# A change to a kernel

A Trainium2 kernel in raw Bass. Each change is traced through the code before it is run; then its result is given, and at the end why.

## The inputs

From the reference program:

~~~python
D_MODEL = 1024
BATCH = 1
SEQ = 128
DEPTH = 2
DEC_BATCH = 1
DEC_SEQ = 128
PAST_LEN = 128
GRID_W = 64
BR_WIDTH = 512
N_BRANCH = 3
RET_HEADS = 4
RET_DK = BR_WIDTH // RET_HEADS
RET_DV = BR_WIDTH // RET_HEADS
RET_CHUNK = 128
NA_HEADS = 4
NA_HD = BR_WIDTH // NA_HEADS
NA_ROWS = 8
NA_COLS = 16
NA_QBLOCK = 16
NA_KBLOCK = 32
CTX_QBLOCK = 128
HG_HEADS = 4
HG_DK = BR_WIDTH // HG_HEADS
HG_DV = BR_WIDTH // HG_HEADS
HG_CHUNK = 32
ROPE_BASE = 10000.0
D_FF = 2816
N_EXPERTS = 8
TOP_K = 2
N_DENSE = (DEPTH + 1) // 2
N_MOE = DEPTH // 2
N_MOD = 6
EPS = 1e-6
F_MIN = 1e-30
NEG_INF = -1e30
D_IN = 12 * BR_WIDTH + N_BRANCH * D_MODEL
SPLITS = [BR_WIDTH * i for i in range(1, 13)]
F32 = jnp.float32
kernel_name = 'hybrid_prefix_diffusion_trunk_step'
_drawn_inputs = setup_inputs
def setup_inputs(seed: int = 0) -> dict:
    key = jax.random.key(seed)
    ks = jax.random.split(key, 24)
    D, W = D_MODEL, BR_WIDTH
    def n(k, shape, s):
        return s * jax.random.normal(k, shape, F32)
    hh = jnp.arange(RET_HEADS, dtype=F32)
    gamma_logit = jnp.log1p(-(2.0 ** (-5.0 - hh))) + (5.0 + hh) * jnp.log(2.0)
    return {
        'x_prompt': n(ks[0], (BATCH, SEQ, D), 1.0),
        'x_sample': n(ks[1], (DEC_BATCH, DEC_SEQ, D), 1.0),
        'c': n(ks[2], (DEC_BATCH, D), 1.0),
        'cache_na_k': n(ks[3], (DEC_BATCH, DEPTH, PAST_LEN, NA_HEADS, NA_HD), 1.0),
        'cache_na_v': n(ks[4], (DEC_BATCH, DEPTH, PAST_LEN, NA_HEADS, NA_HD), 1.0),
        'state_ret': n(ks[5], (DEC_BATCH, DEPTH, 2, RET_HEADS, RET_DK, RET_DV), 1.0),
        'state_hgrn': n(ks[6], (DEC_BATCH, DEPTH, 2, HG_HEADS, HG_DK, HG_DV), 0.5),
        'c_ctx': n(ks[7], (D,), 1.0),
        'w_mod': n(ks[8], (DEPTH, D, N_MOD * D), 0.5 * D ** -0.5),
        'b_mod': n(ks[9], (DEPTH, N_MOD * D), 0.02),
        'norm_g': 1.0 + n(ks[10], (DEPTH, 4, D), 0.02),
        'w_in': n(ks[11], (DEPTH, D, D_IN), D ** -0.5),
        'ret_decay': gamma_logit + n(ks[12], (DEPTH, 2, RET_HEADS), 0.1),
        'na_rpb': n(ks[13], (DEPTH, NA_HEADS, 2 * NA_ROWS - 1, 2 * NA_COLS - 1), 0.1),
        'hg_lb': n(ks[14], (DEPTH, 2, HG_HEADS * HG_DK), 0.1),
        'hg_norm': 1.0 + n(ks[15], (DEPTH, HG_HEADS * HG_DV), 0.02),
        'w_br': n(ks[16], (DEPTH, N_BRANCH, W, D), W ** -0.5),
        'w_o': n(ks[17], (DEPTH, D, D), D ** -0.5),
        'w_ffn_gu': n(ks[18], (N_DENSE, D, 2 * D_FF), D ** -0.5),
        'w_ffn_down': n(ks[19], (N_DENSE, D_FF, D), D_FF ** -0.5),
        'w_router': n(ks[20], (N_MOE, D, N_EXPERTS), D ** -0.5),
        'w_exp_gu': n(ks[21], (N_MOE, N_EXPERTS, D, 2 * D_FF), D ** -0.5),
        'w_exp_down': n(ks[22], (N_MOE, N_EXPERTS, D_FF, D), D_FF ** -0.5),
    }
def setup_inputs(seed=0):
    import zlib
    import numpy as np
    out = dict(_drawn_inputs(seed))
    spreads = {}
    factors = {}
    for name, (base, spread) in spreads.items():
        noise = np.random.default_rng([zlib.crc32(name.encode()), seed]).standard_normal(out[name].shape)
        drawn = base * np.exp(spread * noise) if base else spread * noise
        out[name] = jnp.asarray(drawn.astype(out[name].dtype))
    for name, factor in factors.items():
        out[name] = (out[name] * factor).astype(out[name].dtype)
    return out
~~~

## The kernel

This version passes the check below. Parts that the changes do not touch are left out, as marked.

~~~python
from contextlib import ExitStack
import numpy as np
import concourse.bass as bass
from concourse import mybir
F32 = mybir.dt.float32
R32 = mybir.dt.float32r
I32 = mybir.dt.int32
U32 = mybir.dt.uint32
ALU = mybir.AluOpType
ACT = mybir.ActivationFunctionType
AX_X = mybir.AxisListType.X
P = 128
D = 1024
KD = D // P
# ... lines 15 to 17 left out
L = 2
# ... lines 19 to 22 left out
NMOD = 48
NWIN = 18
GRID_W, NA_COLS = 64, 16
EPS, F_MIN = 1e-6, 1e-30
SLOTS = 3
SLAB = KD * 2 * FS + 2 * D
# ... lines 29 to 31 left out
CONST_W = {"ident": P, "cos": HD, "sin": HD, "above": P, "below": P, "mask_above": P, "mask_below": P,
           "ramp_up": P, "ramp_down": P, "window": P, "iota": 2 * P, "half": 2, "age": 2, "before": P, "ones": P}
CONST_AT = {}
_at = 0
for _k, _n in CONST_W.items():
    CONST_AT[_k] = _at
    _at += _n
NCONST = _at
BR_AFTER = {13: 0, 15: 1, 17: 2}
# ... lines 41 to 61 stand in the diff
STEP = {key[0:1] + key[2:]: c for c, key in enumerate(MIX_SLABS[0])}
def ring_plan():
    uses, before, at, plan = [0] * SLOTS, [None] * SLOTS, 0, {}
    for l in range(L):
        todo = layer_slabs(l)
        if l == 0:
            todo += [("ffn", 0, i) for i in range(NFS)] + [("skip", 0, 1)]
        for key in todo:
            s = at % SLOTS
            at += 1
            if key[0] != "skip":
                plan[key] = (s, uses[s], before[s])
                uses[s] += key[0] != "ffn"
                before[s] = key
    assert at % SLOTS == 0
    return plan, before
def program(nc, x, c_t, b_mod_t, norm_t, lb_t, decay, hgn, rpb, cache_kt, cache_v, s_ret, s_hg, router, consts, levels,
            w_mod, w_in, w_br, w_o, w_ff, y, new_k, new_v, new_ret, new_hg):
    plan, before0 = ring_plan()
    per_expert = [len(range(s, NFS, SLOTS)) for s in range(SLOTS)]
    with ExitStack() as ctx:
        def sb(name, width, dt=F32):
            return ctx.enter_context(nc.sbuf_tensor(name, [P, width], dt))[:, :]
        def sem(name):
            return ctx.enter_context(nc.semaphore(name))
        def shared(whole, parts):
            with ExitStack() as first:
                a = [first.enter_context(nc.sbuf_tensor(n, [P, w], F32))[:, :] for n, w in whole]
            return a, [sb(n, w, R32) for n, w in parts]
        rings = [shared([(f"ring{s}", SLAB)], [(f"ring_lo{s}", SLAB)]) for s in range(SLOTS)]
        ring, ring_lo = [r[0][0] for r in rings], [r[1][0] for r in rings]
        x_sb = sb("x_sb", 2 * D).rearrange("p (g c) -> p g c", g=2)
        gkt = "p (g k t) -> p g k t"
        h_hi, h_lo = (sb(n, 2 * D, R32).rearrange(gkt, g=2, k=KD) for n in ("h_hi", "h_lo"))
# ... lines 96 to 99 left out
        h32 = wide.rearrange(gkt, g=2, k=KD)
# ... lines 101 to 114 left out
        (u,), (_, act_hi, act_lo, _) = shared([("u", 11 * D)], [("u_head", 2 * D), ("act_hi", W), ("act_lo", W), ("u_tail", 8 * D)])
# ... lines 116 to 134 left out
        br_ = sb("br", 2 * D)
        br = br_.rearrange("p (b g c) -> p b g c", b=2, g=2)
# ... lines 137 to 149 left out
        rout_w = sb("rout_w", KD * E).rearrange("p (k e) -> p k e", k=KD)
        cond = sb("cond", KD * 2).rearrange("p (k g) -> p k g", k=KD)
        bm = sb("bm", L * NMOD).rearrange("p (l n) -> p l n", l=L)
        ng = sb("ng", L * 4 * KD).rearrange("p (l n k) -> p l n k", l=L, n=4)
        modc = sb("modc", NMOD * 2).rearrange("p (m k g) -> p m k g", m=6, k=KD)
        mod_raw = sb("mod_raw", L * NMOD * 2)
        lbr = sb("lbr", L * 8).rearrange("p (l n) -> p l n", l=L)
        lbw = sb("lbw", 6 * 8).rearrange("p (n c) -> p n c", n=6)
        lb = sb("lb", L * 8).rearrange("p (l n) -> p l n", l=L)
        olb = sb("olb", L * 8).rearrange("p (l n) -> p l n", l=L)
        dec = sb("dec", L * 8)
        lgw = sb("lgw", 2 * L * 8).rearrange("p (n c) -> p n c", n=2)
        lg = sb("lg", L * 8).rearrange("p (l d h) -> p l d h", l=L, d=2)
        kd = sb("kd", L * 8).rearrange("p (l d h) -> p l d h", l=L, d=2)
# ... lines 164 to 184 left out
        ps = ctx.enter_context(nc.psum_tensor("ps", [P, 8, 512], F32))
# ... lines 186 to 190 left out
        slab_in = [sem(f"slab_in{s}") for s in range(SLOTS)]
        part_in = [[sem(f"part{p}_in{s}") for s in range(SLOTS)] for p in range(NPART)]
# ... lines 193 to 203 left out
        dve_step = sem("dve_step")
        act_step = sem("act_step")
        pool_step = sem("pool_step")
        lbexp_ready = sem("lbexp_ready")
        lbsub_ready = sem("lbsub_ready")
        decabs_ready = sem("decabs_ready")
        declog_ready = sem("declog_ready")
        lg_ready = sem("lg_ready")
        kdx_ready = sem("kdx_ready")
# ... lines 213 to 219 stand in the diff
        ms_ready = sem("ms_ready")
        rs_ready = sem("rs_ready")
        xn_ready = sem("xn_ready")
        xt_done = sem("xt_done")
        ht_dve = sem("ht_dve")
# ... lines 225 to 325 left out
        def released(key):
            kind, l, i = key
            return {"mod": (mod_done, NSLAB_MOD * l + i + 1), "win": (win_done, NWIN * l + i + 1),
                    "br": (pr_done, 6 * l + 2 * i + 2), "wo": (wo_done, 2 * l + i + 1),
                    "ffn": (down_done, i + 1)}[kind]
        def input_count(l, n, g):
            return 4 * l + n + g + 1
        def mix_unit(l, m):
            return MIX_SLABS[l][m // 2], m % 2, (MIX_UNITS * l + m) % SLOTS, MIX_UNITS * l + m
        def mix_used(l, m):
            key, half, _, count = mix_unit(l, m)
            return released(key) if half else (mix_half, count // 2 + 1)
        part_used = (gua_done, gu_done, down_done)
        def part_loaded(p, e, i):
# ... lines 340 to 346 stand in the diff
                    sp.wait_ge(*released(before))
                if key[0] == "ffn":
                    if before[0] == "ffn":
                        load_parts(0, key[2], before[2] + 1)
                    else:
                        load_parts(0, key[2], None, 0, NPART - 1)
                        if key[2] == SLOTS - 1:
                            last_parts(0, 0)
# ... lines 355 to 361 stand in the diff
                for i in range(SLOTS):
                    load_parts(n, i, None, NPART - 1, NPART)
            def load_parts(n, i, used, first=0, end=NPART):
                for p in range(first, end):
                    if used is not None:
                        sp.wait_ge(part_used[p], used)
# ... lines 368 to 374 stand in the diff
                    for i in range(NFS):
                        load(("ffn", 0, i))
            for s in range(SLOTS):
                sp.wait_ge(*released(before0[s]))
                load_parts(1, s, None, 0, NPART - 1)
            last_parts(1, 1)
            def rest_of(e):
                for i in range(SLOTS, NFS):
                    load_parts(e + 1, i, e * NFS + (NFS + i - SLOTS + 1))
            with sp.Fori(0, E - 1) as e:
                rest_of(e)
                for s in range(SLOTS):
                    load_parts(e + 2, s, e * NFS + (NFS + max(i for i in range(NFS) if i % SLOTS == s) + 1))
            rest_of(E - 1)
            for q in (s_kout, s_vout, s_srout, s_shout):
                sp.wait_ge(q, 16 * L)
            sp.wait_ge(s_yout, 16)
        @block.gpsimd
        def _(pool):
            for dst, src in ((con, consts), (cond, c_t), (bm, b_mod_t), (ng, norm_t), (lbr, lb_t), (dec, decay),
                             (rout_w, router), (level_mask, levels)):
                pool.dma_start(dst, src).then_inc(s_const, 16)
            pool.dma_start(x_sb, x).then_inc(s_x, 16)
            def power(out, in_, done, n):
                pool.tensor_tensor(out, in_, con_("half")[:, 0:1].broadcast_to([P, n]), ALU.pow).then_inc(done, 1)
            for l in range(L):
# ... lines 401 to 417 left out
                pool.wait_ge(win_read, NWIN * l + 2)
# ... lines 419 to 425 left out
                pool.wait_ge(win_read, NWIN * l + 6)
                pool.dma_start(new_k[l], stage[:, 1, 0, :]).then_inc(s_kout, 16)
                pool.wait_ge(win_read, NWIN * l + 7)
# ... lines 429 to 440 left out
            pool.wait_ge(x_new, 2 * L)
            pool.dma_start(y, x_sb).then_inc(s_yout, 16)
        @block.scalar
        def _(act):
            A = nc.scalar.activation
# ... lines 446 to 453 left out
            A(cond, cond, ACT.Silu).then_inc(cond_ready, 1)
            act.wait_ge(lbsub_ready, 1)
            A(lbw[:, 1:3, :], lbw[:, 1:3, :], ACT.Exp).then_inc(lbexp_ready, 1)
            act.wait_ge(decabs_ready, 1)
            link(A(lgw[:, 0, :], lgw[:, 0, :], ACT.Exp, scale=-1.0))
            A(lgw[:, 0, :], lgw[:, 0, :], ACT.Ln, bias=con_("ones")[:, 0:1]).then_inc(declog_ready, 1)
            act.wait_ge(kdx_ready, 1)
            A(kd, kd, ACT.Exp).then_inc(kdexp_ready, 1)
            def squares_x(l, n):
# ... lines 463 to 466 left out
                for g in range(2):
                    ins = A(xn[:, g, :], x_sb[:, g, :], ACT.Square, accum_out=ss[:, g:g + 1])
                ins.then_inc(sq_ready, 1)
            def turn_read(l, n):
                w = 4 * l + 2 * (n == 2)
                for g in range(2):
                    act.wait_ge(xt_done, w + g + 1)
                    for k in range(4, KD):
                        m = 0 if n == 0 else 3
                        ins = A(h32[:, g, k, :], ps[:, 5 + 2 * g, (k - 4) * P:(k - 3) * P], ACT.Identity,
                                scale=modc[:, m + 1, k, g:g + 1], bias=modc[:, m, k, g:g + 1])
                    ins.then_inc(ht_act, 1)
            def post_norm(l, n, src):
                for g in range(2):
                    ins = A(xn[:, g, :], src[g], ACT.Square, accum_out=ss[:, g:g + 1])
# ... lines 482 to 494 left out
            def panel(l, j):
                act.wait_ge(win_done, NWIN * l + j + 1)
# ... lines 497 to 527 left out
                for g in range(2):
                    ins = A(dst[g], ps[:, 2 * (j % 2) + g, :], func)
                ins.then_inc(win_read, 1)
            def input_hi(l, n):
                for g in range(2):
                    act.wait_ge(ht_dve, 4 * l + n + g + 1)
                    act.wait_ge(ht_act, 4 * l + n + g + 1)
                    A(h_hi[:, g], h32[:, g], ACT.Copy).then_inc(h_hi_ready, 1)
            def mix_split(l, m):
                if m >= MIX_UNITS:
                    return
                key, half, b, count = mix_unit(l, m)
                s, u, _ = plan[key]
                act.wait_ge(slab_in[s], 16 * (u + 1))
                if m >= SLOTS:
                    act.wait_ge(*mix_used(l, m - SLOTS))
                elif l:
                    act.wait_ge(down_done, NFS)
                A(m_hi[b], ring[s][:, half * UNIT:(half + 1) * UNIT], ACT.Copy).then_inc(mix_hi, 1)
            def branch_hi(l, n, bank):
                act.wait_ge(brt_done, 3 * l + n + 1)
                A(bt_hi.rearrange("p g k t -> p g (k t)"), ps[:, bank:bank + 2, :], ACT.Copy).then_inc(brt_hi, 1)
            def split(p, e, i, count):
# ... lines 551 to 553 left out
                A(w_hi[p], ring[i % SLOTS][:, p * UNIT:(p + 1) * UNIT], ACT.Copy).then_inc(hi_ready[p], 1)
            def ffn(tiles, e, last, first=False):
                base = e * NFS
                for i in range(NFS):
# ... lines 558 to 561 left out
                    if not (i == 0 and first):
                        act.wait_ge(act_ready, base + i)
                    A(act_s[:, 0:tiles, :], ps[:, 4:4 + tiles, 0:FS], ACT.Silu).then_inc(sil_ready, 1)
# ... lines 565 to 567 left out
                    A(act_hi[:, 0:tiles].rearrange("p t j m -> p t (j m)"), ps[:, 6:6 + tiles, 0:FS], ACT.Copy)\
                        .then_inc(acth_ready, 1)
                    split(2, e, i, None if i == 0 and first else base + i)
# ... lines 571 to 576 left out
            def expert(e, last):
                base = e * NFS + NFS
                act.wait_ge(gather_done, e + 1)
                for b in range(2):
                    A(h_hi[:, 0, 4 * b:4 * b + 4, :].rearrange("p k m -> p (k m)"), ps[:, 4 + b, :], ACT.Copy)\
                        .then_inc(gather_read_act, 1)
                rows_out = e_out[:, bass.ds(e * D, D)].rearrange("p (b c) -> p b c", b=2)
                def read_sums():
                    act.wait_ge(down_done, base + NFS)
                    A(rows_out, ps[:, 0:2, :], ACT.Copy).then_inc(acc_read, 1)
                n = act.value_load(count[0:1, bass.ds(e, 1)])
                with act.If(n > P):
                    act.wait_ge(over_gather_done, e + 1)
                    A(h_hi[:, 1].rearrange("p (b k) m -> p b (k m)", b=2), ps[:, 4:6, :], ACT.Copy)
                    A(weighT[:, 0], ps[:, 6, 0:2 * P].rearrange("p (g m) -> p g m", g=2), ACT.Copy).then_inc(over_read_act, 1)
                    ffn(2, e + 1, last)
                    read_sums()
                    A(pair(over_out), ps[:, 2:4, :], ACT.Copy).then_inc(over_acc_read, 1)
                with act.Else():
                    act.sem_inc(over_read_act, 1)
                    act.sem_inc(over_acc_read, 1)
                    ffn(1, e + 1, last)
                    read_sums()
            for l in range(L):
# ... lines 601 to 604 left out
                for d in range(2):
                    for h in range(H):
                        A(ratt[:, d, h, :], con_(("above", "below")[d]), ACT.Exp, scale=lg[:, l, d, h:h + 1])
                        ins = A(q_dec[:, d, h, :], con_(("ramp_up", "ramp_down")[d]), ACT.Exp,
                                scale=lg[:, l, d, h:h + 1])
                ins.then_inc(exps_ready, 1)
                if l:
                    mix_split(l, 0)
                act.wait_ge(mod_ready, l + 1)
                turn_read(l, 0)
                input_hi(l, 0)
# ... lines 616 to 626 stand in the diff
                    mix_split(l, 2 * c + 4)
                    if j in BR_AFTER and j < NWIN - 1:
                        mix_split(l, 2 * c + 5)
                        mix_split(l, 2 * c + 6)
                    if j == 12:
                        branch_hi(l, 0, 4)
                    if j == 14:
                        branch_hi(l, 1, 4)
                    if j == 6:
# ... lines 636 to 638 left out
                        A(state_out.rearrange("p (b c) -> p b c", b=2), ps[:, 4:6, :], ACT.Copy).then_inc(rst_read, 1)
# ... lines 640 to 643 left out
                    if j in (9, 10):
# ... lines 645 to 647 left out
                        A(dst, ps[:, 6:8, :], ACT.Sigmoid).then_inc(t_read_act, 1)
                act.wait_ge(ho_done, l + 1)
                for g in range(2):
                    for h in range(H):
                        ins = A(f_pre[:, (4 * g + h) * HD:(4 * g + h + 1) * HD], ps[:, 6 + g, h * HD:(h + 1) * HD], ACT.Square,
# ... lines 653 to 655 left out
                A(q_lev.rearrange("p (b c) -> p b c", b=2), ps[:, 4:6, :], ACT.Copy).then_inc(ks_read, 1)
                act.wait_ge(hst_done, l + 1)
                act.wait_ge(s_srout, 16 * (l + 1))
                A(state_out.rearrange("p (b c) -> p b c", b=2), ps[:, 4:6, :], ACT.Copy).then_inc(hst_read, 1)
# ... lines 660 to 662 left out
                for g in range(2):
                    act.wait_ge(mt_done, 2 * l + g + 1)
                    A(h_hi[:, g].rearrange("p (b k) t -> p b (k t)", b=2), ps[:, 4 + 2 * g:6 + 2 * g, :], ACT.Copy)\
# ... lines 666 to 672 left out
                if l == 0:
                    act.wait_ge(mod_rest, 1)
# ... lines 675 to 677 left out
                if l == 0:
                    input_hi(0, 2)
                    ffn(2, 0, True, True)
                    act.wait_ge(down_done, NFS)
                    post_norm(l, 3, [ps[:, 2 * g:2 * g + 2, :].rearrange("p b c -> p (b c)") for g in range(2)])
                else:
                    act.wait_ge(rdiff_ready, 1)
                    A(rw[:, :, 1:2], rw[:, :, 1:2], ACT.Exp).then_inc(rexp_ready, 1)
                    act.wait_ge(place_ready, 1)
                    act.sem_inc(acc_read, 1)
                    with act.Fori(0, E - 1) as e:
                        expert(e, False)
                    expert(E - 1, True)
                    for e in range(E):
                        act.wait_ge(weigh_done, e + 1)
                        A(weighT[:, e % 2], ps[:, 4 + e % 2, 0:2 * P].rearrange("p (g m) -> p g m", g=2), ACT.Copy)\
                            .then_inc(weigh_read, 1)
                    act.wait_ge(y_ready, 1)
                    post_norm(l, 3, [ff_y[:, g, :] for g in range(2)])
# ... lines 697 to 712 stand in the diff
                    pe.wait_ge(xn_ready, w + g + 1)
                    for k in range(KD):
                        ins = nc.tensor.transpose(ps[:, 4 + 2 * g + k // 4, (k % 4) * P:(k % 4 + 1) * P],
                                                  xn[:, g, k * P:(k + 1) * P], ident)
                    ins.then_inc(xt_done, 1)
            def product(out, a_hi, a_lo, b_hi, b_lo, start, stop):
                mm(out, a_hi, b_lo, start=start, stop=False, skip_group_check=True)
                mm(out, a_lo, b_hi, start=False, stop=False, skip_group_check=True)
                return mm(out, a_hi, b_hi, start=False, stop=stop, skip_group_check=True)
            def unit(l, step, half, blocks):
                key, half, b, count = mix_unit(l, 2 * step + half)
                pe.wait_ge(mix_lo, count + 1)
                pe.wait_ge(mix_hi, count + 1)
                lo = ring_lo[plan[key][0]][:, half * UNIT:(half + 1) * UNIT]
                return [v.rearrange("p (k c) -> p k c", k=blocks) for v in (m_hi[b], lo)]
            def panel(l, j):
                if j >= 2:
# ... lines 730 to 747 stand in the diff
                    ins.then_inc((mix_half, win_done)[half], 1)
            def turn_panel(l, q):
                pe.wait_ge(win_read, NWIN * l + STAGED[q] + 1)
                if q < 2:
                    pe.wait_ge(rope_ready, 2 * l + q + 1)
# ... lines 753 to 756 left out
                for g in range(2):
                    src = rope[:, 0, :] if (q < 2 and g == 1) else stage[:, q % 2, g, :]
                    for h in range(H):
                        ins = nc.tensor.transpose(ps[:, 6 + g, h * P:(h + 1) * P], src[:, h * HD:(h + 1) * HD], ident)
                ins.then_inc(t_done, 1)
            def turn_heads(l, n, src, bank):
                pe.wait_ge(br_ready, 3 * l + n + 1)
                for g in range(2):
                    for h in range(H):
                        ins = nc.tensor.transpose(ps[:, bank + g, h * P:(h + 1) * P], src[:, g, h * HD:(h + 1) * HD], ident)
                ins.then_inc(brt_done, 1)
            def level(l, v):
# ... lines 769 to 774 left out
                for u in range(8):
                    ins = mm(ps[:, 6 + u // 4, (u % 4) * P:(u % 4 + 1) * P], k_lev[:, u * P:(u + 1) * P],
                             q[:, u * P:(u + 1) * P], start=True, stop=True)
                ins.then_inc(lev_done, 1)
            def project(l, n):
                pe.wait_ge(brt_read, 3 * l + n + 1)
                pe.wait_ge(brt_hi, 3 * l + n + 1)
                pe.wait_ge(win_read, NWIN * l + 14 + 2 * n)
                for part in range(2):
                    hi, lo = unit(l, STEP["br", n], part, 2)
                    for half in range(2):
                        cols = slice(half * 512, (half + 1) * 512)
                        for g in range(2):
                            for k in range(2):
                                ins = product(ps[:, 2 * half + g, :], bt_hi[:, g, 2 * part + k, :], bt_lo[:, g, 2 * part + k, :],
# ... lines 790 to 794 left out
            def turn_merged(l):
                pe.wait_ge(merged_ready, l + 1)
                pe.wait_ge(hst_read, l + 1)
                for g in range(2):
                    for k in range(KD):
# ... lines 800 to 802 left out
            def output(l):
# ... lines 804 to 806 left out
                for half in range(2):
                    for part in range(2):
                        hi, lo = unit(l, STEP["wo", half], part, 4)
                        for g in range(2):
                            for k in range(4):
                                ins = product(ps[:, 2 * g + half, :], h_hi[:, g, 4 * part + k, :], h_lo[:, g, 4 * part + k, :],
                                              hi[:, k, :], lo[:, k, :], part == 0 and k == 0, part == 1 and k == 3)
                        ins.then_inc((mix_half, wo_done)[part], 1)
            def gate_rows(l, n, m):
                if l == 0 and n == 0:
                    pe.wait_ge(mod_rest, 1)
# ... lines 818 to 822 left out
                for g in range(2):
                    for k in range(KD):
                        col = modc[:, m, k, g:g + 1].broadcast_to([P, P])
                        ins = mm(ps[:, 4 + 2 * g + k // 4, (k % 4) * P:(k % 4 + 1) * P], col, ident, start=True, stop=True)
                ins.then_inc(gb_done, 1)
            def ffn(tiles, base, acc_wait):
                for i in range(NFS + 1):
# ... lines 830 to 836 left out
                    if i < NFS:
                        for p, done in ((0, gua_done), (1, gu_done)):
                            pe.wait_ge(lo_ready[p], base + (i + 1))
                            pe.wait_ge(hi_ready[p], base + (i + 1))
                            blocks = [v.rearrange("p (k c) -> p k c", k=4)
                                      for v in (w_hi[p], ring_lo[i % SLOTS][:, p * UNIT:(p + 1) * UNIT])]
                            for t in range(tiles):
                                for k in range(4):
                                    ins = product(ps[:, 4 + t, :], h_hi[:, t, 4 * p + k, :], h_lo[:, t, 4 * p + k, :],
                                                  blocks[0][:, k, :], blocks[1][:, k, :], p == 0 and k == 0, p == 1 and k == 3)
                            ins.then_inc(done, 1)
                    if i:
                        blocks = [v.rearrange("p (j c) -> p j c", j=2)
                                  for v in (w_hi[2], ring_lo[(i - 1) % SLOTS][:, 2 * UNIT:3 * UNIT])]
# ... lines 851 to 870 left out
            def expert(e, base):
# ... lines 872 to 878 left out
                with pe.If(n > P):
# ... lines 880 to 886 left out
                    ffn(2, base, acc_wait)
# ... lines 888 to 894 left out
                with pe.Else():
                    pe.sem_inc(over_gather_done, 1)
                    pe.sem_inc(over_sum_done, 1)
                    ffn(1, base, acc_wait)
            def pieces(l, j):
                if j in (1, 2, 5, 6, 8, 9, 10):
                    turn_panel(l, (1, 2, 5, 6, 8, 9, 10).index(j))
                if j == 3:
                    pe.wait_ge(t_read_dve, 5 * l + 2)
                    for g in range(2):
                        for h in range(H):
                            ins = mm(ps[:, 4 + g, h * P:(h + 1) * P], rkT[:, g, h, :], rqT[:, g, h, :], start=True, stop=True)
                    ins.then_inc(ratt_done, 1)
                if j == 4:
# ... lines 909 to 911 left out
                    pe.wait_ge(win_read, NWIN * l + 3)
                    for g in range(2):
                        for h in range(H):
                            out = ps[:, 4 + g, h * HD:(h + 1) * HD]
                            ins = mm(out, ratt[:, g, h, :], rv_hi[:, g, h * HD:(h + 1) * HD], start=True, stop=(g == 0))
                            if g:
                                mm(out, qdec[:, 0, h, :], state0[:, 0, h, :], start=False, stop=False)
                                ins = mm(out, qdec[:, 1, h, :], state0[:, 1, h, :], start=False, stop=True)
                    ins.then_inc(ro_done, 1)
                if j == 6:
                    pe.wait_ge(ro_read, l + 1)
                    pe.wait_ge(kdec_ready, l + 1)
                    for d in range(2):
                        for h in range(H):
                            ins = mm(ps[:, 4 + d, h * HD:(h + 1) * HD], kdec[:, d, h * HD:(h + 1) * HD],
                                     rv_hi[:, 0, h * HD:(h + 1) * HD], start=True, stop=True)
                    ins.then_inc(rst_done, 1)
                if j == 7:
# ... lines 930 to 932 left out
                    for s, keys in ((0, nkT[:, 1]), (1, ckT)):
                        for h in range(H):
                            ins = mm(ps[:, 4 + s, h * P:(h + 1) * P], nqT[:, 1, h, :], keys[:, h, :], start=True, stop=True)
                    ins.then_inc(na1_done, 1)
                if j == 8:
                    pe.wait_ge(na1_read, l + 1)
                    for h in range(H):
                        ins = mm(ps[:, 4, h * P:(h + 1) * P], nqT[:, 0, h, :], nkT[:, 0, h, :], start=True, stop=True)
# ... lines 941 to 954 left out
                if j == 11:
                    pe.wait_ge(pt0_read, l + 1)
                    for h in range(H):
                        hc = slice(h * HD, (h + 1) * HD)
                        mm(ps[:, 4, hc], pT0[:, h, :], nv[:, 0, hc], start=True, stop=True)
                    for h in range(H):
                        hc = slice(h * HD, (h + 1) * HD)
                        mm(ps[:, 5, hc], pT1[:, 0, h, :], nv[:, 1, hc], start=True, stop=False)
                        ins = mm(ps[:, 5, hc], pT1[:, 1, h, :], cv[:, hc], start=False, stop=True)
                    ins.then_inc(pv_done, 1)
                    level(l, 0)
                if j == 12:
                    pe.wait_ge(br_ready, 3 * l + 2)
                    turn_heads(l, 0, br[:, 0], 4)
# ... lines 969 to 971 left out
                if j == 14:
                    turn_heads(l, 1, br[:, 1], 4)
# ... lines 974 to 979 left out
            def recurrence_out(l):
# ... lines 981 to 983 left out
                for g in range(2):
                    for h in range(H):
                        hc = slice(h * HD, (h + 1) * HD)
                        u = 4 * g + h
                        ins = mm(ps[:, 6 + g, hc], hatt[:, u * P:(u + 1) * P], rv_hi[:, g, hc], start=True, stop=(g == 0))
                        if g:
                            mm(ps[:, 7, hc], q_lev[:, hc], state0[:, 0, h, :], start=False, stop=False)
                            ins = mm(ps[:, 7, hc], q_lev[:, W + h * HD:W + (h + 1) * HD], state0[:, 1, h, :],
# ... lines 992 to 1000 left out
                for d in range(2):
                    for h in range(H):
                        hc = slice(h * HD, (h + 1) * HD)
                        ins = mm(ps[:, 4 + d, hc], q_lev[:, d * W + h * HD:d * W + (h + 1) * HD], rv_hi[:, 0, hc],
                                 start=True, stop=True)
# ... lines 1006 to 1015 stand in the diff
                    if j in BR_AFTER:
                        project(l, BR_AFTER[j])
                        if j < NWIN - 1:
                            level(l, 3 if j == 13 else 6)
                turn_merged(l)
                output(l)
                gate_rows(l, 0, 2)
                turn_rows(l, 2)
                pe.wait_ge(ht_dve, 4 * l + 4)
                pe.wait_ge(ht_act, 4 * l + 4)
                if l == 0:
                    pe.wait_ge(h_hi_ready, input_count(0, 2, 1))
                    pe.wait_ge(h_lo_ready, input_count(0, 2, 1))
                    ffn(2, 0, lambda: pe.wait_ge(post_read, 1))
                else:
                    for g in range(2):
                        for k in range(KD):
                            ins = mm(ps[:, 0, g * E:(g + 1) * E], h32[:, g, k, :], rout_w[:, k, :], start=(k == 0), stop=(k == KD - 1))
                    ins.then_inc(rlog_done, 1)
                    for g in range(2):
                        for k in range(KD):
# ... lines 1037 to 1039 left out
                    mm(ps[:, 0, 0:E], con_("before"), sel[:, 0, :], start=True, stop=True)
                    mm(ps[:, 0, E:2 * E], con_("before"), sel[:, 1, :], start=True, stop=False)
                    mm(ps[:, 0, E:2 * E], con_("ones"), sel[:, 0, :], start=False, stop=True)
                    for g in range(2):
                        ins = mm(ps[:, 0, 2 * E:3 * E], con_("ones"), sel[:, g, :], start=(g == 0), stop=(g == 1))
# ... lines 1045 to 1047 left out
                    with pe.Fori(0, E) as e:
                        expert(e, e * NFS + NFS)
                    pe.wait_ge(acc_read, E + 1)
                    for e in range(E + 1):
# ... lines 1052 to 1058 left out
                        if e:
                            pe.wait_ge(weigh_read, e)
                            for g in range(2):
                                for half in range(2):
                                    a = (e - 1) * D + half * 512
                                    ins = mm(ps[:, 2 * g + half, :], weighT[:, (e - 1) % 2, g, :], e_out[:, a:a + 512],
# ... lines 1065 to 1068 left out
        def _(dve):
# ... lines 1070 to 1075 left out
            def own(ins, s, value):
                ins.then_inc(s, 1)
                dve.wait_ge(s, value)
# ... lines 1079 to 1093 left out
            own(V.scalar_tensor_tensor(lgf, dec, 0.0, lgw[:, 0, :], ALU.min, ALU.subtract), lg_ready, 1)
# ... lines 1095 to 1115 left out
            def modulation(l, first, end, raw, done, value):
                blocks = slice(first * KD, end * KD)
                link(V.tensor_tensor(modc.rearrange("p m k g -> p (m k) g")[:, blocks], raw.rearrange("p (n g) -> p n g", g=2),
                                     bm[:, l, blocks].unsqueeze(2).broadcast_to([P, (end - first) * KD, 2]), ALU.add))
                for m, n in ((1, 0), (4, 2)):
                    if first <= m < end:
                        ins = V.scalar_tensor_tensor(modc[:, m], modc[:, m], 1.0,
                                                     ng[:, l, n, :].unsqueeze(2).broadcast_to([P, KD, 2]), ALU.add, ALU.mult)
                for m, n in ((2, 1), (5, 3)):
                    if first <= m < end:
                        ins = V.tensor_tensor(modc[:, m], modc[:, m], ng[:, l, n, :].unsqueeze(2).broadcast_to([P, KD, 2]), ALU.mult)
                own(ins, done, value)
            def rotate(l, q):
                dve.wait_ge(win_read, NWIN * l + q + 1)
# ... lines 1130 to 1133 left out
                src = stage[:, q % 2, 1, :]
# ... lines 1135 to 1156 left out
            def retention_out(l):
# ... lines 1158 to 1171 left out
                dve.wait_ge(win_read, NWIN * l + 4)
                V.tensor_tensor(br[:, 0], br[:, 0], rg_hg, ALU.mult).then_inc(br_ready, 1)
# ... lines 1174 to 1240 left out
            def mix_split(l, m):
                key, half, b, count = mix_unit(l, m)
# ... lines 1243 to 1245 left out
                V.tensor_tensor(ring_lo[s][:, part], ring[s][:, part], m_hi[b].bitcast(F32), ALU.subtract).then_inc(mix_lo, 1)
# ... lines 1247 to 1249 left out
            def gated(l, n):
                if n:
                    dve.wait_ge(brt_done, 3 * l + 2)
                dve.wait_ge(win_read, NWIN * l + 14 + 2 * n)
                for half in range(2):
                    dve.wait_ge(pr_done, 6 * l + 2 * n + half + 1)
                    cols = slice(half * 512, (half + 1) * 512)
                    src = ps[:, 2 * half:2 * half + 2, :]
# ... lines 1258 to 1272 left out
            def recurrence_out(l):
                dve.wait_ge(win_read, NWIN * l + 12)
# ... lines 1275 to 1279 left out
                for u in range(8):
                    hc = slice((u % 4) * HD, (u % 4 + 1) * HD)
                    ins = V.scalar_tensor_tensor(br[:, 0, u // 4, hc], ps[:, 6 + u // 4, hc], hrs[:, u:u + 1],
                                                 rg_hg[:, u // 4, hc], ALU.mult, ALU.mult)
                ins.then_inc(br_ready, 1)
            def residual(l, n):
# ... lines 1286 to 1291 left out
                own(V.tensor_tensor(x_sb, x_sb, xn, ALU.add), x_new, w)
            def split(p, i, count):
                dve.wait_ge(hi_ready[p], count + 1)
                part = slice(p * UNIT, (p + 1) * UNIT)
                V.tensor_tensor(ring_lo[i % SLOTS][:, part], ring[i % SLOTS][:, part], w_hi[p].bitcast(F32), ALU.subtract)\
                    .then_inc(lo_ready[p], 1)
            def ffn(tiles, base, last):
# ... lines 1299 to 1312 left out
            def routing():
                dve.wait_ge(rlog_done, 1)
                own(V.tensor_copy(rl.rearrange("p g e -> p (g e)"), ps[:, 0, 0:2 * E]), rcopy_ready, 1)
# ... lines 1316 to 1328 left out
                own(V.tensor_tensor(sel, sel, r1, ALU.add), sel_ready, 1)
# ... lines 1330 to 1344 left out
                own(V.tensor_copy(count, ps[:, 0, 2 * E:3 * E]), place_ready, 1)
            def expert(e, base, last):
                one = bass.ds(e, 1)
# ... lines 1348 to 1351 left out
                for b in range(2):
                    dve.wait_ge(gather_read_act, e * 2 + (b + 1))
                    blocks = slice(4 * b, 4 * b + 4)
                    ins = V.tensor_tensor(h_lo[:, 0, blocks, :].rearrange("p k m -> p (k m)"), ps[:, 4 + b, :],
                                          h_hi.bitcast(F32)[:, 0, blocks, :].rearrange("p k m -> p (k m)"), ALU.subtract)
                ins.then_inc(gather_read_dve, 1)
                n = dve.value_load(count[0:1, one])
                with dve.If(n > P):
# ... lines 1360 to 1368 left out
                    ffn(2, base, last)
# ... lines 1370 to 1373 left out
                with dve.Else():
# ... lines 1375 to 1377 left out
                    ffn(1, base, last)
            for l in range(L):
# ... lines 1380 to 1382 left out
                    ins = V.tensor_tensor(ratt[:, d], ratt[:, d], con_(name).unsqueeze(1).broadcast_to([P, H, P]), ALU.mult)
                link(ins)
                V.tensor_tensor(decays, ratt[:, 0], ratt[:, 1], ALU.add)
                dve.wait_ge(s_bias, 16 * (l + 1))
                link(V.tensor_tensor(bias, bias, con_("window").unsqueeze(1).broadcast_to([P, H, P]), ALU.add))
                if l:
# ... lines 1389 to 1403 stand in the diff
                turned(l, 0, pair(u1[:, 0:D]))
                rotate(l, 1)
                ahead(l, "win", 2)
                turned(l, 1, pair(u1[:, D:2 * D]))
                ahead(l, "win", 3)
                retention(l)
                ahead(l, "win", 4)
                retention_out(l)
                V.memset(f_sufx, 1.0)
                ahead(l, "win", 5)
                turned(l, 2, pair(u2[:, 0:D]))
                ahead(l, "win", 6)
                turned(l, 3, pair(u2[:, D:2 * D]))
                ahead(l, "win", 7)
                logits1(l)
                ahead(l, "win", 8)
# ... lines 1420 to 1422 left out
                ahead(l, "win", 9)
# ... lines 1424 to 1426 left out
                ahead(l, "win", 10)
# ... lines 1428 to 1431 left out
                ahead(l, "win", 11)
# ... lines 1433 to 1435 left out
                ahead(l, "win", 12)
# ... lines 1437 to 1439 left out
                ahead(l, "win", 13)
                level_read(l, 2)
                products(l, 3)
                ahead(l, "br", 0)
# ... lines 1444 to 1446 left out
                ahead(l, "win", 14)
                heads_turned(l, 1, 4)
                level_read(l, 4)
                products(l, 5)
                ahead(l, "win", 15)
                level_read(l, 5)
# ... lines 1453 to 1461 stand in the diff
                level_read(l, NLEV)
                recurrence_keys(l)
                ahead(l, "win", 17)
                recurrence_out(l)
                heads_turned(l, 2, 6)
                mix_split(l, MIX_UNITS - 3)
# ... lines 1468 to 1481 left out
                if l == 0:
                    input_lo(0, 2)
                    ffn(2, 0, True)
                else:
                    routing()
                    own(V.memset(ff_y, 0.0), over_sum_read, 1)
                    with dve.Fori(0, E - 1) as e:
# ... lines 1489 to 1502 left out
def _layout(a):
# ... lines 1504 to 1506 left out
    def panels(w, width, blocks):
        lead = w.shape[:-2]
        n = w.shape[-1] // width
        v = w.reshape(lead + (blocks, P, n, width))
        k = len(lead)
        return v.transpose(tuple(range(k)) + (k + 2, k + 1, k, k + 3)).reshape(lead + (n, P, blocks * width))
    out = {}
    out["x"] = np.concatenate([g("x_prompt")[0], g("x_sample")[0]], axis=1)
    out["c_t"] = np.stack([g("c_ctx"), g("c")[0]]).reshape(2, KD, P).transpose(2, 1, 0).reshape(P, KD, 2)
    out["b_mod_t"] = g("b_mod").reshape(L, NMOD, P).transpose(2, 0, 1)
    out["norm_t"] = g("norm_g").reshape(L, 4, KD, P).transpose(3, 0, 1, 2)
    out["lb_t"] = g("hg_lb").reshape(L, 2, H, HD).transpose(3, 0, 1, 2).reshape(P, L, 8)
    out["decay"] = np.broadcast_to(g("ret_decay").reshape(1, L * 8), (P, L * 8))
    out["hgn"] = np.broadcast_to(g("hg_norm")[:, None, :], (L, P, W))
# ... lines 1521 to 1525 left out
    out["cache_v"] = g("cache_na_v")[0].reshape(L, P, W)
    out["s_ret"] = g("state_ret")[0].transpose(0, 3, 1, 2, 4)
    out["s_hg"] = g("state_hgrn")[0].transpose(0, 3, 1, 2, 4)
    out["router"] = g("w_router")[0].reshape(KD, P, E).transpose(1, 0, 2)
    out["consts"] = _constants(rows)
# ... lines 1531 to 1537 stand in the diff
    gu = np.concatenate([g("w_ffn_gu"), g("w_exp_gu")[0]])
    gu = gu.reshape(E + 1, KD, P, 2, NFS, FS).transpose(0, 4, 2, 1, 3, 5).reshape(E + 1, NFS, P, KD * 2 * FS)
    down = np.concatenate([g("w_ffn_down"), g("w_exp_down")[0]])
    down = down.reshape(E + 1, NFS, 2, P, D).transpose(0, 1, 3, 2, 4).reshape(E + 1, NFS, P, 2 * D)
    out["w_ff"] = np.concatenate([gu, down], axis=3)
    return {k: c(v) for k, v in out.items()}
def _constants(rows):
# ... lines 1545 to 1549 left out
    cos = np.repeat(np.cos(ang)[:, :, None, :], 2, axis=2).reshape(P, HD)
    sin = np.stack([-np.sin(ang), np.sin(ang)], axis=2).reshape(P, HD)
    q = rows % GRID_W
    first = np.clip(q - NA_COLS // 2, 0, GRID_W - NA_COLS)[:, None]
    inside = (q[None, :] >= first) & (q[None, :] < first + NA_COLS)
    parts = {
# ... lines 1556 to 1560 left out
        "half": np.full((P, 2), -0.5), "age": np.concatenate([P - 1 - m, m], axis=1), "before": m < n, "ones": np.ones((P, P)),
    }
    return np.concatenate([parts[k] for k in CONST_W], axis=1).astype(np.float32)
_INS = ["x", "c_t", "b_mod_t", "norm_t", "lb_t", "decay", "hgn", "rpb", "cache_kt", "cache_v", "s_ret", "s_hg", "router",
        "consts", "levels", "w_mod", "w_in", "w_br", "w_o", "w_ff"]
_OUTS = [(P, 2 * D), (L, P, W), (L, P, W), (L, P, 2 * W), (L, P, 2 * W)]
def kernel(**inputs):
# ... lines 1568 to 1578 left out
    for i, shape in enumerate(_OUTS):
# ... lines 1580 to 1583 left out
    y = _np.asarray(y).reshape(P, 2, D)
    states = [_np.asarray(s).reshape(L, P, 2, H, HD).transpose(0, 2, 3, 1, 4)[None] for s in (sr, sh)]
    return (_np.ascontiguousarray(y[:, 0])[None], _np.ascontiguousarray(y[:, 1])[None],
            _np.asarray(k).reshape(1, L, P, H, HD), _np.asarray(v).reshape(1, L, P, H, HD),
            _np.ascontiguousarray(states[0]), _np.ascontiguousarray(states[1]))
~~~

## The check

Each version is built for the chip and then run in the instruction-level simulator with its race detector on. The run must end, and the outputs must be finite and agree with the reference within bounds. A version can fail by a data race, a semaphore race, a deadlock, NaN or inf, wrong values, a read of memory that it has not written, or a refusal by the build. The simulator fills memory that was never written with NaN and refuses most reads of bytes that still belong to an earlier tile. The race detector takes semaphore waits and drains, with what follows from them, as order. Queue order serves between TensorE's matmuls and transposes, except in the row-tile case below; on another engine it does not order a compute instruction's write after an earlier compute instruction's read, whatever the distance. It also counts as data races, when nothing orders them, two engines on one PSUM bank and 32-partition quadrant, reads included; two matmuls from different row tiles of one tiling mode into one bank and quadrant; and two Pool instructions in which different Q7 cores both read or both write the same 16 partitions, the cores being counted from each operand's start partition. A wait on an engine's compute instruction covers its earlier compute instructions. Most reads of SBUF or PSUM bytes last written under another tensor's name are refused, padding included.

## Change 1, to the kernel above

~~~diff
--- before.py
+++ after.py
@@ -41,21 +41,16 @@
 STAGED = [0, 1, 4, 5, 7, 8, 9]
 NSLAB_MOD = 12
 MOD_FIRST = 4
-MOD_PANELS = 14
-MOD_BEFORE = [L * NSLAB_MOD - MOD_FIRST - (MOD_PANELS - 1)] + [1] * (MOD_PANELS - 1) + [0] * (NWIN - MOD_PANELS)
-assert MOD_FIRST + sum(MOD_BEFORE) == L * NSLAB_MOD
-def mod_before(j):
-    at = MOD_FIRST + sum(MOD_BEFORE[:j])
-    return range(at, at + MOD_BEFORE[j])
+MOD_SPLIT = -(-MOD_FIRST // SLOTS)
+MOD_TURNS = L * NSLAB_MOD // SLOTS
 def layer_slabs(l):
-    slabs = [("mod", 0, i) for i in range(MOD_FIRST)] if l == 0 else []
+    slabs = [("skip", l, 0)]
+    if l == 0:
+        slabs = [("mod", n // NSLAB_MOD, n % NSLAB_MOD) for n in range(L * NSLAB_MOD)] + slabs
     for j in range(NWIN):
-        if l == 0:
-            slabs += [("mod", n // NSLAB_MOD, n % NSLAB_MOD) for n in mod_before(j)]
         slabs.append(("win", l, j))
         if j in BR_AFTER:
             slabs.append(("br", l, BR_AFTER[j]))
-    slabs.insert(3 if l == 0 else 0, ("skip", l, 0))
     return slabs + [("wo", l, 0), ("wo", l, 1)]
 MIX_SLABS = [[key for key in layer_slabs(l) if key[0] in ("win", "br", "wo")] for l in range(L)]
 MIX_UNITS = 2 * len(MIX_SLABS[0])
@@ -213,7 +208,7 @@
         kdexp_ready = sem("kdexp_ready")
         kd_ready = sem("kd_ready")
         mod_done = sem("mod_slab_done")
-        mod_read = sem("mod_slab_read")
+        mod_read = sem("mod_read")
         mod_rest = sem("mod_rest_ready")
         mod_ready = sem("mod_ready")
         sq_ready = sem("sq_ready")
@@ -340,7 +335,7 @@
             return part_in[p][i % SLOTS], e * (16 * per_expert[i % SLOTS]) + 16 * (i // SLOTS + 1)
         @block.sync
         def _(sp):
-            source = {"mod": w_mod, "win": w_in, "br": w_br, "wo": w_o, "ffn": w_ff}
+            source = {"win": w_in, "br": w_br, "wo": w_o, "ffn": w_ff}
             def load(key):
                 s, _, before = plan[key]
                 if before is not None and before[0] != "ffn":
@@ -355,7 +350,7 @@
                     return
                 if before is not None and before[0] == "ffn":
                     sp.wait_ge(*released(before))
-                src = source[key[0]][key[1], key[2]]
+                src = w_mod[key[1] * NSLAB_MOD + key[2]] if key[0] == "mod" else source[key[0]][key[1], key[2]]
                 sp.dma_start(ring[s][:, 0:src.shape[1]], src).then_inc(slab_in[s], 16)
             def last_parts(l, n):
                 sp.wait_ge(wo_done, 2 * l + 2)
@@ -368,7 +363,16 @@
                     part = slice(p * UNIT, (p + 1) * UNIT)
                     sp.dma_start(ring[i % SLOTS][:, part], w_ff[n, i][:, part]).then_inc(part_in[p][i % SLOTS], 16)
             for l in range(L):
-                for key in layer_slabs(l):
+                slabs = layer_slabs(l)
+                if l == 0:
+                    for s in range(SLOTS):
+                        load(slabs[s])
+                    with sp.Fori(1, MOD_TURNS) as t:
+                        for s in range(SLOTS):
+                            sp.wait_ge(mod_done, t * SLOTS + (s - SLOTS + 1))
+                            sp.dma_start(ring[s][:, 0:KD * 512], w_mod[t * SLOTS + s]).then_inc(slab_in[s], 16)
+                    slabs = slabs[MOD_TURNS * SLOTS:]
+                for key in slabs:
                     if key[0] != "skip":
                         load(key)
                 if l == 0:
@@ -616,11 +620,6 @@
                 for m in range(l, SLOTS):
                     mix_split(l, m)
                 for j in range(NWIN):
-                    if l == 0 and j < MOD_PANELS:
-                        slabs = mod_before(j)
-                        act.wait_ge(mod_done, slabs[-1] + 1)
-                        A(mod_raw[:, 8 * slabs[0]:8 * slabs[-1] + 8], ps[:, 2 * (j % 2) + 1, 0:8 * len(slabs)], ACT.Copy)\
-                            .then_inc(mod_read, 1)
                     c = STEP["win", j]
                     mix_split(l, 2 * c + 3)
                     panel(l, j)
@@ -697,16 +696,16 @@
         @block.tensor
         def _(pe):
             mm = nc.tensor.matmul
-            def slab(key, blocks):
-                s, u, _ = plan[key]
-                pe.wait_ge(slab_in[s], 16 * (u + 1))
-                return ring[s][:, 0:KD * 512].rearrange("p (k c) -> p k c", k=blocks)
-            def modulate(n, out):
-                w = slab(("mod", n // NSLAB_MOD, n % NSLAB_MOD), KD)
-                for c in range(4):
-                    for k in range(KD):
-                        ins = mm(out[:, 2 * c:2 * c + 2], w[:, k, c * P:(c + 1) * P], cond[:, k, :], start=(k == 0), stop=(k == KD - 1))
-                ins.then_inc(mod_done, 1)
+            def modulate(first, end, bank):
+                with pe.Fori(first, end) as t:
+                    for s in range(SLOTS):
+                        pe.wait_ge(slab_in[s], t * 16 + 16)
+                        w = ring[s][:, 0:KD * 512].rearrange("p (k c) -> p k c", k=KD)
+                        for c in range(4):
+                            out = ps[:, bank, bass.ds(t * (8 * SLOTS) + (8 * s + 2 * c), 2)]
+                            for k in range(KD):
+                                ins = mm(out, w[:, k, c * P:(c + 1) * P], cond[:, k, :], start=(k == 0), stop=(k == KD - 1))
+                        ins.then_inc(mod_done, 1)
             def turn_rows(l, n):
                 w = 4 * l + 2 * (n == 2)
                 for g in range(2):
@@ -730,18 +729,14 @@
                     pe.wait_ge(win_read, NWIN * l + j - 1)
                 if j >= 14:
                     pe.wait_ge(pr_read, 6 * l + j - 13)
-                if l == 0:
-                    for i, n in enumerate(mod_before(j)):
-                        modulate(n, ps[:, 2 * (j % 2) + 1, 8 * i:8 * i + 8])
                 if j == 0:
                     pe.wait_ge(h_hi_ready, input_count(l, 0, 1))
                     pe.wait_ge(h_lo_ready, input_count(l, 0, 1))
                     pe.wait_ge(mod_ready, l + 1)
+                    pe.wait_ge(mod_read, 1)
                 for half in range(2):
                     hi, lo = unit(l, STEP["win", j], half, 4)
                     for g in range(2):
-                        if g and half == 0 and l == 0 and j < MOD_PANELS:
-                            pe.wait_ge(mod_read, j + 1)
                         for k in range(4):
                             ins = product(ps[:, 2 * (j % 2) + g, :], h_hi[:, g, 4 * half + k, :], h_lo[:, g, 4 * half + k, :],
                                           hi[:, k, :], lo[:, k, :], half == 0 and k == 0, half == 1 and k == 3)
@@ -1006,10 +1001,12 @@
                 ins.then_inc(hst_done, 1)
                 turn_heads(l, 2, br[:, 0], 6)
             pe.wait_ge(cond_ready, 1)
-            for n in range(MOD_FIRST):
-                modulate(n, ps[:, 0, 8 * n:8 * n + 8])
+            modulate(0, MOD_SPLIT, 0)
+            turn_rows(0, 0)
+            modulate(MOD_SPLIT, MOD_TURNS, 1)
             for l in range(L):
-                turn_rows(l, 0)
+                if l:
+                    turn_rows(l, 0)
                 for j in range(NWIN):
                     panel(l, j)
                     pieces(l, j)
@@ -1389,15 +1386,21 @@
                     mix_split(l, 0)
                 rows(l, 0)
                 if l == 0:
-                    dve.wait_ge(mod_done, MOD_FIRST)
+                    dve.wait_ge(mod_done, MOD_SPLIT * SLOTS)
                     modulation(0, 0, 2, ps[:, 0, 0:8 * MOD_FIRST], mod_ready, 1)
                 else:
-                    dve.wait_ge(mod_read, MOD_PANELS)
+                    dve.wait_ge(mod_read, 1)
                     modulation(1, 0, 6, mod_raw[:, 2 * NMOD:4 * NMOD], mod_ready, 2)
                 turn_read(l, 0)
                 input_lo(l, 0)
                 for m in range(l, SLOTS):
                     mix_split(l, m)
+                if l == 0:
+                    dve.wait_ge(mod_done, L * NSLAB_MOD)
+                    cut = 8 * SLOTS * MOD_SPLIT
+                    V.tensor_copy(mod_raw[:, 0:cut], ps[:, 0, 0:cut])
+                    own(V.tensor_copy(mod_raw[:, cut:], ps[:, 1, cut:2 * L * NMOD]), mod_read, 1)
+                    modulation(0, 2, 6, mod_raw[:, 8 * MOD_FIRST:2 * NMOD], mod_rest, 1)
                 ahead(l, "win", 0)
                 rotate(l, 0)
                 ahead(l, "win", 1)
@@ -1453,9 +1456,6 @@
                 products(l, 6)
                 ahead(l, "br", 1)
                 gated(l, 1)
-                if l == 0:
-                    dve.wait_ge(mod_read, 1 + next(j for j in range(NWIN) if NSLAB_MOD - 1 in mod_before(j)))
-                    modulation(0, 2, 6, mod_raw[:, 8 * MOD_FIRST:2 * NMOD], mod_rest, 1)
                 level_read(l, 6)
                 products(l, NLEV)
                 ahead(l, "win", 16)
@@ -1531,7 +1531,7 @@
     m, n = rows[:, None], rows[None, :]
     levels = [((m >> (v + 1)) == (n >> (v + 1))) & ((m >> v) != (n >> v)) for v in range(NLEV)] + [m == n]
     out["levels"] = np.stack(levels, axis=1).astype(np.int32)
-    out["w_mod"] = panels(g("w_mod"), 512, KD)
+    out["w_mod"] = panels(g("w_mod"), 512, KD).reshape(L * NSLAB_MOD, P, KD * 512)
     out["w_in"] = panels(g("w_in"), 512, KD)
     out["w_br"] = panels(g("w_br"), D, 4)[:, :, 0]
     out["w_o"] = panels(g("w_o"), 512, KD)
~~~

### Trace

**Step 1. Hunks in order.**
- Constants and `layer_slabs`: the 24 modulation slabs of layer 0 go first, then a skip; MOD_SPLIT and MOD_TURNS are new.
- Semaphore `mod_read` gets a new hardware name only.
- sync: `w_mod` is indexed flat; slabs 3 to 23 are loaded in a register loop on `mod_done` and `slab_in`.
- scalar: its copies into `mod_raw`, with their `mod_done` waits and `mod_read` increments, go away.
- tensor: `modulate` becomes a loop with a register-held PSUM column, banks 0 and 1; `panel` loses its interleaved modulation and one wait, and gains `mod_read >= 1`; `turn_rows(0, 0)` moves between two modulate loops.
- vector: waits become 6, 1 and 24; it copies PSUM into `mod_raw` itself; `modulation(0, 2, 6)` moves earlier.
- Layout: `w_mod` is reshaped to (24, P, 4096).

**Step 2. Constants and ring plan.** MOD_SPLIT = ceil(4/3) = 2, MOD_TURNS = 24/3 = 8; SLOTS and L are defined above them. Layer 0 has 24 + 1 + 18 + 3 + 2 = 48 entries, so ffn i still lands on slot i % 3, with 11 ffn and a skip making 60. Layer 1 adds 24, giving 84, divisible by 3, so the assert holds. The skip is position 24, slot 0. win 0 is position 25, slot 1, use 8, before = slab 22; win 1 is slot 2, before = slab 23; win 2 is slot 0, before = slab 21. MIX_SLABS filters mod and skip out, so unit numbers keep their values.

**Step 3. Does the sync loop overwrite a slab in use?** Slabs 0, 1, 2 go through `load` with before None. The loop waits `mod_done >= 3t + s - 2`. For t = 1: 1, 2, 3, which are the finishing counts of slabs 0, 1, 2. For t = 4: 10, 11, 12, freeing slabs 9, 10, 11. For t = 7: 19, 20, 21, freeing 18, 19, 20. `mod_done` is incremented by the last matmul of a slab, and matmuls finish in program order. Then `slabs[24:]` begins with the skip; win 0 waits 23, win 1 waits 24, win 2 waits 22 through `released`. Each matches the former occupant. The negative constant at s = 0 is safe in value, since t starts at 1.

**Step 4. Semaphore values on `slab_in`.** Tensor waits `t * 16 + 16`, that is 16 at t = 0 and 128 at t = 7. Each slot has eight modulation loads. A next load on that slot is issued only after `mod_done` shows the slab consumed, so two loads never share the semaphore in flight. win 0 on slot 1 has u = 8 and is awaited at 144, the ninth load. No wait can be met by another increment.

**Step 5. Indices and shapes.** `panels` gives (2, 12, P, 4096); the reshape puts layer l, slab i at 12l + i, the same number as n. The static form uses `key[1] * NSLAB_MOD + key[2]`, the loop `t * SLOTS + s`. One index leaves [P, 4096], equal to `ring[s][:, 0:KD * 512]`. Register indices into DRAM already stand in `w_ff[n, i]`, reached with `e + 1`. `source` no longer has "mod", and the conditional never looks it up for one. The aliased `ring_lo` names are not involved: the modulation reads `ring`, which the DMA wrote under that name.

**Step 6. PSUM columns.** The output starts at 24t + 8s + 2c, which is 8n + 2c. Loop one: t = 0, s = 0, c = 0 gives 0; t = 1, s = 2, c = 3 gives 46, ending at 48. Loop two: t = 2 starts at 48; t = 7 ends at 168 + 22 + 2 = 192, below 512. Both stay in one bank. Could `start=True` spoil a neighbour? It clears written bits of the whole bank but no data, as the Trainium skill says on its PSUM page, and each eight-matmul group closes before the next starts, so no open sum loses its bits. The output is fp32 at a multiple of four bytes. The skill names no bar on a register-held PSUM start for a matmul; whether the builder has one stays a small uncertainty. Twelve offsets per trip need registers, a modest number.

**Step 7. Banks between engines.** Bank 0 is finished at `mod_done` = 6. Vector waits `MOD_SPLIT * SLOTS` = 6, then reads columns 0:32 there. Tensor meanwhile runs `turn_rows(0, 0)` on banks 4 to 7 and the second loop on bank 1. Scalar reads banks 5 and 7, vector 4 and 6, each after `xt_done`. The late copies read bank 0 and bank 1 after `mod_done >= 24`, when tensor has ended all modulation. Panel 0 writes banks 0 and 1: could it start too early? It waits `pe.wait_ge(mod_read, 1)`, and `mod_read` is attached to the second copy, whose completion covers the first copy and the earlier bank 0 reads. The removed `mod_read, j + 1` wait protected modulation results in bank `2 * (j % 2) + 1` that no longer exist; panel 1 uses banks 2 and 3, untouched by modulation.

**Step 8. `mod_raw`.** cut = 48. The copies write 0:48 and 48:192 from equal widths, PSUM to SBUF on vector with a single PSUM input. Column 8n + 2c + g is the old layout. `own` waits for the second copy, so `mod_raw[:, 32:96]`, which spans both, is complete before `modulation(0, 2, 6)`. Layer 1 reads 96:192, with nobody else writing.

**Step 9. Does the early `modulation(0, 2, 6)` hit scalar's `turn_read`?** It writes modc blocks 16 to 47, m = 2 to 5. Scalar's `turn_read(0, 0)` uses m + 1 and m with m = 0, blocks 0 to 15. These are disjoint bytes. Tensor's gate rows use m = 2 after `mod_rest >= 1`, which now comes sooner. The value 1 is raised once.

**Step 10. A cycle?** Vector, before the copies, runs `rows`, waits 6, `turn_read`, `input_lo`, then splits units 0, 1, 2. Those need scalar's splits, which need win 0 and win 1 in the ring, loaded after `mod_done` 23 and 24. Tensor reaches 24 with only `xn_ready` from vector, raised in `rows` before any such wait. So the splits proceed, vector passes 24, copies, and raises `mod_read`; only then does panel 0 run. Scalar's unit 3 needs `mix_half` from panel 0, and vector reaches `ahead(0, "win", 0)` only after `mod_read`. Nothing vector needs before `mod_read` comes from panel 0.

**Step 11. Leftover names.** Every printed use of `mod_before`, `MOD_PANELS` and `slab(` is removed. `if l: turn_rows(l, 0)` keeps layer 1's transposes and avoids a second set in layer 0. `cond_ready` still precedes the first matmul. In layer 1, `mod_read >= 1` is met already and nothing further is expected of it.

**Step 12. Weighing.** No printed line leaves an access unordered or a count short. The riskiest new access is panel 0's write into banks 0 and 1 against vector's copies, closed by `pe.wait_ge(mod_read, 1)`. What remains is the builder's acceptance of the register-held matmul output and its registers. The forecast is a pass.

Verdict before the run: it passes the check (chance of passing: 88 in 100).

### Result

The version passed the check.

## Why change 1 passed

A near version failed with a data race:

~~~text
PsumBankConflict: PSUM bank conflict (core 0): DVE READ(ps) and the earlier PE WRITE(ps) both use PSUM bank 0, partitions 0-31, and nothing orders them: the earlier instruction is PE instruction #137 and engine DVE is only synchronized with PE instructions through #128.
Prior Instruction I-2318 :  PE Matmult out=[dt.float32@ps_set:R[PE_tmp_2316][[4096, 128], [1, 2]]] in=[dt.float32@cond_set:[[16, 128], [1, 2]], dt.float32@ring1_set+128:[[6144, 128], [1, 128]]] start_tensor_calc=True stop_tensor_calc=False tile_size=(128, 128) tile_position=(0, 0) 
[cut]
~~~

From that version to this one (the hunks that bear on the fault; one other is left out):

~~~diff
--- before.py
+++ after.py
@@ -42,4 +42,5 @@
 NSLAB_MOD = 12
 MOD_FIRST = 4
+MOD_SPLIT = -(-MOD_FIRST // SLOTS)
 MOD_TURNS = L * NSLAB_MOD // SLOTS
 def layer_slabs(l):
@@ -696,9 +697,5 @@
         def _(pe):
             mm = nc.tensor.matmul
-            def slab(key, blocks):
-                s, u, _ = plan[key]
-                pe.wait_ge(slab_in[s], 16 * (u + 1))
-                return ring[s][:, 0:KD * 512].rearrange("p (k c) -> p k c", k=blocks)
-            def modulate(first, end):
+            def modulate(first, end, bank):
                 with pe.Fori(first, end) as t:
                     for s in range(SLOTS):
@@ -706,5 +703,5 @@
                         w = ring[s][:, 0:KD * 512].rearrange("p (k c) -> p k c", k=KD)
                         for c in range(4):
-                            out = ps[:, 0, bass.ds(t * (8 * SLOTS) + (8 * s + 2 * c), 2)]
+                            out = ps[:, bank, bass.ds(t * (8 * SLOTS) + (8 * s + 2 * c), 2)]
                             for k in range(KD):
                                 ins = mm(out, w[:, k, c * P:(c + 1) * P], cond[:, k, :], start=(k == 0), stop=(k == KD - 1))
@@ -1005,7 +1002,7 @@
                 turn_heads(l, 2, br[:, 0], 6)
             pe.wait_ge(cond_ready, 1)
-            modulate(0, -(-MOD_FIRST // SLOTS))
+            modulate(0, MOD_SPLIT, 0)
             turn_rows(0, 0)
-            modulate(-(-MOD_FIRST // SLOTS), MOD_TURNS)
+            modulate(MOD_SPLIT, MOD_TURNS, 1)
             for l in range(L):
                 if l:
@@ -1390,5 +1387,5 @@
                 rows(l, 0)
                 if l == 0:
-                    dve.wait_ge(mod_done, MOD_FIRST)
+                    dve.wait_ge(mod_done, MOD_SPLIT * SLOTS)
                     modulation(0, 0, 2, ps[:, 0, 0:8 * MOD_FIRST], mod_ready, 1)
                 else:
~~~

The easiest place to break is vector's early read of PSUM bank 0 in `modulation(0, 0, 2, ps[:, 0, 0:8 * MOD_FIRST], ...)`, while tensor is still modulating. It needs slabs 0 to 3 only, but the loop runs whole turns of three, so `modulate(0, MOD_SPLIT, 0)` writes slabs 0 to 5 in bank 0.

The rule is in the check's text and on the skill's PSUM page: two engines on one bank and quadrant conflict even at different columns.

The near version waited for `MOD_FIRST`, 4. Each slab is 4 x 8 = 32 matmuls, so "through #128" is the end of slab 3. #137 is the ninth matmul of slab 4: c = 1, k = 0. The message agrees with `ring1_set+128` and `start_tensor_calc=True`. That instruction lies in the first loop, and waiting for `MOD_SPLIT * SLOTS`, 6, orders it.

The wait alone would leave slabs 6 to 23, which the near version also put in bank 0, unordered with the same read (not run). Passing `1` to the second `modulate` moves them to bank 1.

The later copies of both banks wait for `mod_done` 24, and `pe.wait_ge(mod_read, 1)` holds panel 0 off banks 0 and 1 until they end.

On a chip. No chip run of this version is shown, and a pass in the simulator leaves that open.

The trace in hindsight. The forecast was right. Step 7 decided it: vector waits for 6 before reading bank 0, tensor's second loop is in bank 1, and the copies sit between 24 on `mod_done` and 1 on `mod_read`. The recounts agree: 48, 60 and 84 ring entries, waits 1 to 3, 10 to 12 and 19 to 21, columns ending at 48 and 192. Step 12 named panel 0's write as the riskiest access; the near run broke at the early bank 0 read, which step 7 had also closed. Step 7's banks 4 and 6 for vector, and step 10's claim about what vector needs before `mod_read`, rest partly on left-out lines. The pass settles the doubt of steps 6 and 12: the build accepts the register-held matmul output and its registers.

To carry over. When unrolled matmuls are rolled into a loop of whole turns, recount how many results the loop writes to the PSUM bank, and check that another engine's early read waits for the last of them, with later turns in another bank or held until that read ends.
